# A change to a kernel

A Trainium2 kernel in raw Bass. Each change is traced through the code before it is run; then its result is given, and at the end why.

## The inputs

From the reference program:

~~~python
D_MODEL = 1024
BATCH = 1
SEQ = 512
DEPTH = 2
HEAD_DIM = 64
GROUP_HEADS = 4
GROUP_WIDTH = GROUP_HEADS * HEAD_DIM
N_GROUPS = 4
D_MIX = N_GROUPS * GROUP_WIDTH
NSA_HEADS = GROUP_HEADS
GDN_HEADS = GROUP_HEADS
MLSTM_HEADS = GROUP_HEADS
CMP_STRIDE = 16
CMP_BLOCK = 2 * CMP_STRIDE
CMP_HIDDEN = 256
SLC_BLOCK = 64
N_SLC = 16
N_LOCAL_SLC = 2
WINDOW = 512
Q_BLOCK = 128
FORCE = 1e6
N_BUCKETS = 32
MAX_DISTANCE = 128
SC_WIDTH = 3
GDN_CONV = 4
GDN_CHUNK = 64
MLSTM_CHUNK = 64
D_FF = 2816
N_SUBLAYERS = 3
EPS = 1e-6
D_IN = sum(s for _, s in IN_LAYOUT)
D_MIX_2 = D_MODEL
D_SGU = D_MIX_2 // 2
SGU_GROUPS = 4
SGU_GROUP_DIM = D_SGU // SGU_GROUPS
CHUNK = 128
D_ATTN = D_MIX_2 - D_SGU
N_HEADS = 4
HEAD_DIM_2 = D_ATTN // N_HEADS // 2
V_HEAD_DIM = 2 * HEAD_DIM_2
ROT_DIM = HEAD_DIM_2 // 4
ROPE_THETA = 500000.0
CONV_WIDTH = 3
D_IN_2 = 2 * D_SGU + 3 * D_ATTN
_first_inputs = second_inputs
_narrow_inputs = second_inputs
_drawn_inputs = setup_inputs
def setup_inputs(seed=0):
    out = dict(first_inputs(seed))
    for name, value in second_inputs(seed + 1).items():
        if name != "x":
            out[name + "_2"] = value
    return out
def setup_inputs(seed=0):
    import zlib
    import numpy as np
    out = dict(_drawn_inputs(seed))
    spreads = {}
    factors = {'q_norm_g': 8.0,
     'k_norm_g': 8.0,
     'gdn_norm_g': 8.0,
     'mlstm_norm_g': 8.0,
     'mix_norm_g': 2.828,
     'lambda_q1_2': 4.917,
     'lambda_k1_2': 3.483}
    for name, (base, spread) in spreads.items():
        noise = np.random.default_rng([zlib.crc32(name.encode()), seed]).standard_normal(out[name].shape)
        drawn = base * np.exp(spread * noise) if base else spread * noise
        out[name] = jnp.asarray(drawn.astype(out[name].dtype))
    for name, factor in factors.items():
        out[name] = (out[name] * factor).astype(out[name].dtype)
    return out
~~~

## The kernel

This version passes the check below. Parts that the changes do not touch are left out, as marked.

~~~python
from contextlib import ExitStack
import numpy as np
import concourse.bass as bass
from concourse import mybir
F32 = mybir.dt.float32
F32R = mybir.dt.float32r
I32 = mybir.dt.int32
ALU = mybir.AluOpType
ACT = mybir.ActivationFunctionType
AX = mybir.AxisListType
P = 128
T = 512
TT = T // P
# ... lines 14 to 85 left out
PA_Q, PA_KS, PA_KW, PA_KC, PA_VC, PA_VSW, PS, PB_B, PB_C, PB_X = 0, 2, 3, 4, 5, 6, 7, 8, 10, 12
PC_Q, PC_K, PC_V, PC_Z, PD_Q, PD_K, PD_V, PD_O = 14, 16, 18, 20, 22, 24, 26, 28
R_I, R_F, R_AL, R_BE = 32, 64, 68, 96
K_BE, K_GC, K_A, K_M, NCOL = 12, 16, 20, 24, 28
H = 4
HD = 64
# ... lines 92 to 108 left out
SCALE_BANK = (2, 3, 4, 7)
ORDER = (PS, PD_V, PD_V + 1, PD_K, PD_Q, PD_K + 1, PD_Q + 1, PA_KC, PD_O, PD_O + 1,
# ... lines 111 to 130 left out
def places():
    at = {}
    def put(p, q, *step):
        at.setdefault((p, q), []).append(step)
# ... lines 135 to 141 left out
        put(5, h, "d_scales", h)
    put(5, 3, "gate_exps")
    for j in range(2):
# ... lines 145 to 150 stand in the diff
    for h, a, b in ((0, (9, 3), (10, 0)), (1, (10, 2), (11, 0)), (2, (15, 3), (16, 3)), (3, (17, 1), (17, 3))):
        put(*a, "d_sum", h)
        put(*b, "d_div", h)
# ... lines 154 to 170 left out
    for i, taps in enumerate((((20, 2), (21, 0), (21, 1), (21, 3)), ((22, 0), (22, 2), (23, 0), (23, 1)),
                              ((23, 3), (24, 0), (24, 2), (25, 0)), ((25, 1), (25, 3), (26, 0), (26, 0)),
                              ((27, 0), (27, 1), (27, 2), (27, 3)), ((28, 0), (28, 0), (28, 1), (28, 2)))):
        for d, (p, q) in enumerate(taps):
# ... lines 175 to 203 left out
def places2():
    at = {}
    def put(p, q, *step):
        at.setdefault((p, q), []).append(step)
# ... lines 208 to 217 left out
    for c, (p, q) in enumerate(((5, 1), (6, 1), (8, 0), (9, 1), (11, 1), (12, 1), (14, 3), (15, 1))):
        put(p, q, "rope", c)
    for h, (p, q) in enumerate(((7, 0), (10, 0), (13, 0), (16, 1))):
# ... lines 221 to 224 left out
    for h, t in enumerate((((13, 2), (13, 3), (14, 1), (14, 2)), ((16, 0), (16, 1), (16, 3), (17, 1)),
# ... lines 226 to 228 left out
    for h, (p, q) in enumerate(((15, 0), (17, 3), (19, 2))):
# ... lines 230 to 236 left out
X_ID, X_ONE, X_BO, X_CM, X_CMT, X_SA, X_CS, X_SG, X_EPS = 0, P, 2 * P, 3 * P, 4 * P, 5 * P, 5 * P + 4, 5 * P + 32, 5 * P + 33
# ... lines 238 to 251 left out
FIRST_COUNTS = {"w_in0": 688, "w_in1": 688, "w_hi": 86, "w_lo": 86, "w_used": 86, "sil": 4, "g_mul": 4, "g_hi": 44,
    "g_lo": 44, "x_new": 24, "x_mid": 16, "ada_in0": 480, "ada_in1": 480, "ada_in2": 96, "ada_in3": 96, "ada_sum": 72,
# ... lines 254 to 260 stand in the diff
    "c_xu": 20, "c_zp": 24, "c_pu": 24, "c_u": 2, "c_uc": 2, "c_w": 2, "c_wc": 2, "c_wp": 3, "c_vn": 8,
    "c_o": 4, "c_od": 4, "c_sp": 3, "c_st": 12, "a_x2": 10, "a_x2h": 2, "a_x2l": 2, "a_v": 15,
    "a_v6": 1, "a_yc": 4, "a_exp": 4, "a_cmp": 9, "a_cv": 8,
# ... lines 264 to 267 left out
SECOND_COUNTS = {"w_in0": 704, "w_in1": 704, "w_hi": 88, "w_lo": 88, "w_used": 88, "sil": 22, "g_mul": 22, "g_hi": 22,
    "g_lo": 22, "x_new": 16, "ada_in0": 16, "ada_in1": 16, "mod_set": 1, "pool": 26, "sumsq": 2, "ms": 4,
    "ln": 12, "rstd": 4, "last_sq": 4, "hf": 32, "h_hi": 32, "h_lo": 32, "pm": 20, "conv_silu": 8, "b_pool": 1,
    "b_cv": 3, "b_ss": 1, "b_rs": 1, "n_sq": 4, "n_ss": 4, "n_rs": 4, "n_out": 4, "d_vt": 4, "d_vd": 4,
# ... lines 272 to 283 left out
def n_mr(k):
    return 6 + k
# ... lines 286 to 399 left out
def build(nc, a, out):
    ctx = ExitStack()
    with ctx:
# ... lines 403 to 405 left out
        def place(name, shape, dt=F32, at=None):
            size = 4 * int(np.prod(shape[1:]))
            if at is None:
                at = top[0]
                top[0] += (size + 31) // 32 * 32
            return nc.alloc_sbuf_tensor_at(name, shape, dt, offset=at)
# ... lines 412 to 453 left out
        acc = place("acc", [P, 2, 2])
        o_cst_end = {"bm": top[0]}
        bm = place("bm", [P, H, T])
# ... lines 457 to 462 stand in the diff
        xin = place("xin", [P, TT, D], at=o_g + 13 * TB)
        ada0 = [place(f"ada0{j}", [P, KT, D], at=at) for j, at in enumerate((o_g + 28 * TB, o_h))]
        o_sq = o_misc - 4 * TB - 3 * TB
        adaw = [place(f"adaw{j}", [P, D], at=at)
                for j, at in enumerate((o_sq, o_ex[0], o_misc - 4 * TB, o_misc - 2 * TB))]
        def pmv(name, tile, shape, dt=F32):
            return place(name, shape, dt, at=o_g + int(tile * TB))
# ... lines 470 to 480 left out
        tH = [pmv(f"tH{i}", t, [P, TT, W2], F32R) for i, t in enumerate((22, 26, 30))]
        tL = [pmv(f"tL{i}", t, [P, TT, W2], F32R) for i, t in enumerate((24, 28, 32))]
        tF = [pmv(f"tF{i}", t, [P, TT, W2]) for i, t in enumerate((24, 28, 32))]
# ... lines 484 to 486 left out
        RW = [pmv(f"RW{i}", t, [P, 4 * TT, P]) for i, t in enumerate((34, 38))]
        HB = [[place("hf11", [P, TT, W2], at=o_ex[0]), pmv("hf21", 42, [P, TT, W2])],
              [pmv("hf12", 16, [P, TT, W2]), pmv("hf22", 20, [P, TT, W2])]]
        far = [pmv(f"far{i}", t, [P, KH, P], F32R) for i, t in enumerate((22, 25))]
        sA, sB = (place(f"sum{i}", [P, 2 * TT, P], at=at) for i, at in enumerate((o_wr, o_wr + KH * WT)))
# ... lines 492 to 510 left out
        MR = gf
# ... lines 512 to 519 left out
        YH = [pmv(f"YH{i}", t, [P, T], F32R) for i, t in enumerate(Y_HIGH)]
        YL = [pmv(f"YL{i}", t, [P, T], F32R) for i, t in enumerate(Y_EARLY)]
# ... lines 522 to 535 left out
        KB = [htv(f"KB{i}", 14 + i, [P, TT, P]) for i in range(2)]
        VB = [htv(f"VB{i}", 10 + i, [P, TT, P]) for i in range(2)]
        KTM = [htv(f"KTM{i}", 8 + i, [P, TT, P]) for i in range(2)]
# ... lines 539 to 544 stand in the diff
        VN = place("VN", [P, H, HD], at=o_misc - 2 * TB)
        X2HL = [pmv(f"X2HL{i}", (PC_Q, PC_Z)[i], [P, 16, 2 * 32], F32R) for i in range(2)]
        o_s = o_misc - 7 * TB
# ... lines 548 to 584 left out
        YH2 = [pmv(f"YH2{i}", t[0], [P, T], F32R)[:, :] for i, t in enumerate(Y2_SPLIT)] + [hH[:, 6, :], hH[:, 7, :]]
        YL2 = [pmv(f"YL2{i}", t[1], [P, T], F32R)[:, :] for i, t in enumerate(Y2_SPLIT)] + [hL[:, 6, :], hL[:, 7, :]]
# ... lines 587 to 599 left out
        RT = acc[:, :, :].rearrange("p a b -> p (a b)")
        ident = cst[:, X_ID:X_ID + P]
        ones = cst[:, X_ONE:X_ONE + P]
# ... lines 603 to 608 stand in the diff
        eps64 = cst[:, X_E64:X_E64 + 1]
        bank = [ctx.enter_context(nc.psum_tensor(f"bank{i}", [P, 512], F32)) for i in range(8)]
        P_OUT = [None] + [bank[b][:, c] for b, c in ((0, HALVES[0]), (1, HALVES[0]), (7, HALVES[0]), (4, HALVES[0]),
# ... lines 612 to 614 left out
        def bc(ap, shape):
            return ap.broadcast_to(shape)
        S = Names()
        layer_sems = []
        names = {}
        def sem(name, layered=True):
            s = ctx.enter_context(nc.semaphore(name))
            if layered:
                layer_sems.append(s)
                names[s.num] = name
            return s
        S.const_in = sem("const_in", False)
        S.x_in = sem("x_in", False)
        S.x_turned = sem("x_turned", False)
        S.x_copied = sem("x_copied", False)
        S.tab_in = sem("tab_in", False)
        S.tab_set = sem("tab_set", False)
        S.bias_ps = sem("bias_ps", False)
        S.bias_sb = sem("bias_sb", False)
        S.bias_out = sem("bias_out", False)
        S.skew_in = sem("skew_in", False)
        S.bm_ps = sem("bm_ps", False)
        S.bm_set = sem("bm_set", False)
        S.cb_set = sem("cb_set", False)
        S.fin = sem("fin", False)
        S.stored = sem("stored", False)
        S.pos_in = sem("pos_in", False)
        S.trig_v = sem("trig_v", False)
        S.trig_a = sem("trig_a", False)
        S.flat = sem("flat", False)
        S.cond = sem("cond", False)
        S.sq0 = sem("sq0")
        S.sq0_used = sem("sq0_used", False)
        S.ada0_done = sem("ada0_done", False)
        S.w_in0 = sem("w_in0")
        S.w_in1 = sem("w_in1")
        S.w_hi = sem("w_hi")
        S.w_lo = sem("w_lo")
        S.w_used = sem("w_used")
        S.sil = sem("sil")
        S.g_mul = sem("g_mul")
        S.g_hi = sem("g_hi")
        S.g_lo = sem("g_lo")
        S.x_new = sem("x_new")
        S.x_mid = sem("x_mid")
        S.x_part = sem("x_part")
        S.r_in0 = sem("r_in0")
        S.r_in1 = sem("r_in1")
        S.r_in = [S.r_in0, S.r_in1]
        S.q_sum = sem("q_sum")
        S.q_hi = sem("q_hi")
        S.q_lo = sem("q_lo")
        S.q_p = sem("q_p")
        S.q_c = sem("q_c")
        S.q_v = sem("q_v")
        S.q_s = sem("q_s")
        S.t_s = sem("t_s")
        S.t_hi = sem("t_hi")
        S.t_lo = sem("t_lo")
        S.t_d = sem("t_d")
        S.c_zero = sem("c_zero")
        S.o_used = sem("o_used")
        S.x_half = sem("x_half")
        S.par_in = sem("par_in", False)
        S.ada_in0 = sem("ada_in0")
        S.ada_in1 = sem("ada_in1")
        S.ada_in2 = sem("ada_in2")
        S.ada_in3 = sem("ada_in3")
        S.ada_sum = sem("ada_sum")
        S.ada_done = sem("ada_done")
        S.mod_set = sem("mod_set")
        S.pool = sem("pool")
        S.sumsq = sem("sumsq")
        S.ms = sem("ms")
        S.ln = sem("ln")
        S.rstd = sem("rstd")
        S.last_sq = sem("last_sq")
        S.half_ps = sem("half_ps")
        S.hf = sem("hf")
        S.h_hi = sem("h_hi")
        S.h_lo = sem("h_lo")
        S.mixc_in0 = sem("mixc_in0")
        S.mixc_in1 = sem("mixc_in1")
        S.mixc_in2 = sem("mixc_in2")
        S.mixc_in3 = sem("mixc_in3")
        S.pm = sem("pm")
        S.cv = sem("cv")
        S.conv_silu = sem("conv_silu")
        S.g_sig = sem("g_sig")
        S.sm_v = sem("sm_v")
        S.sm_a = sem("sm_a")
        S.ar_ps = sem("ar_ps")
        S.colp = sem("colp")
        S.b_pool = sem("b_pool")
        S.b_cv = sem("b_cv")
        S.b_ss = sem("b_ss")
        S.b_rs = sem("b_rs")
        S.n_sq = sem("n_sq")
        S.n_ss = sem("n_ss")
        S.n_rs = sem("n_rs")
# ... lines 715 to 720 stand in the diff
        S.d_one = sem("d_one")
        S.d_s = sem("d_s")
        S.d_wd = sem("d_wd")
        S.d_wt = sem("d_wt")
        S.d_nd = sem("d_nd")
        S.d_post = sem("d_post")
        S.d_sv = sem("d_sv")
        S.o_sq = sem("o_sq")
        S.o_v = sem("o_v")
        S.o_rs = sem("o_rs")
        S.o_t = sem("o_t")
        S.c_kt = sem("c_kt")
        S.c_v1 = sem("c_v1")
        S.c_vt = sem("c_vt")
        S.c_a = sem("c_a")
        S.c_bp = sem("c_bp")
        S.c_gp = sem("c_gp")
        S.c_grp = sem("c_grp")
        S.c_v2 = sem("c_v2")
        S.c_kk = sem("c_kk")
        S.c_kq = sem("c_kq")
        S.c_qd = sem("c_qd")
        S.c_xt = sem("c_xt")
        S.c_nk = sem("c_nk")
        S.c_z = sem("c_z")
        S.c_zc = sem("c_zc")
        S.c_xz = sem("c_xz")
        S.c_xu = sem("c_xu")
        S.c_zp = sem("c_zp")
        S.c_pu = sem("c_pu")
        S.c_u = sem("c_u")
        S.c_uc = sem("c_uc")
        S.c_w = sem("c_w")
        S.c_wc = sem("c_wc")
        S.c_wp = sem("c_wp")
        S.c_vn = sem("c_vn")
        S.c_o = sem("c_o")
        S.c_od = sem("c_od")
        S.c_sp = sem("c_sp")
        S.c_st = sem("c_st")
        S.a_x2 = sem("a_x2")
        S.a_x2h = sem("a_x2h")
        S.a_x2l = sem("a_x2l")
        S.a_v = sem("a_v")
        S.a_v6 = sem("a_v6")
        S.a_yc = sem("a_yc")
        S.a_exp = sem("a_exp")
        S.a_cmp = sem("a_cmp")
        S.a_cv = sem("a_cv")
        S.a_s = sem("a_s")
        S.a_l = sem("a_l")
        S.a_nm = sem("a_nm")
        S.a_e = sem("a_e")
        S.a_t = sem("a_t")
        S.a_tc = sem("a_tc")
        S.a_pv = sem("a_pv")
        S.a_yv = sem("a_yv")
        S.y_hi = sem("y_hi")
        S.y_lo = sem("y_lo")
        S.w_in = [S.w_in0, S.w_in1]
        S.ws_in = S.ada_in0
        S.bs_in = S.ada_in1
        S.ws_set = S.b_pool
        S.lam_v = S.b_cv
        S.lam_ps = S.b_ss
        S.lam_e = S.b_rs
        S.gelu = S.conv_silu
        S.rot_ps = S.c_kt
        S.rot_cos = S.c_qd
        S.rot_sin = S.c_v1
        S.rot_x = S.c_v2
        S.va_t = S.d_vt
        S.va_sb = S.d_vd
        S.vg_t = S.c_vt
        S.vg_sb = S.c_a
        S.mixed = S.c_u
        S.mix_b = S.c_uc
        S.mix_y = S.c_w
        S.s_ps = S.a_s
        S.s_max = S.a_l
        S.s_neg = S.a_nm
        S.s_exp = S.a_e
        S.s_small = S.a_v
        S.s_diff = S.a_cv
# ... lines 805 to 820 left out
        def at(s, n):
            return base[s.num] + n
# ... lines 823 to 826 left out
        def _(sp):
            sp.dma_start(cst[:, :], a["cst"]).then_inc(S.const_in, 16)
            sp.dma_start(xin[:, :, :], a["x"].rearrange("(t p) d -> p t d", p=P)).then_inc(S.x_in, 16)
            sp.dma_start(cond[:, :], bc(a["c"], [P, D])).then_inc(S.const_in, 16)
# ... lines 831 to 853 left out
            def pair(f, q, w, l):
# ... lines 855 to 960 left out
            def layer2(l):
# ... lines 962 to 964 left out
                sp.dma_start(BS[:, :, :], bc(a["sgu_b"][l], [P, 4, P])).then_inc(S.bs_in, 16)
# ... lines 966 to 980 left out
        def _(act):
            def hi(u, count, tiles, n, first=False):
# ... lines 983 to 985 left out
                act.activation(wH[n][:, 0:tiles, :], wR[n][:, 0:tiles, :], ACT.Copy).then_inc(S.w_hi, 1)
            def hi_in(p, tiles):
# ... lines 988 to 990 left out
                act.activation(high[:, 0:tiles, :], wR[p % 2][:, 0:tiles, :], ACT.Copy).then_inc(S.w_hi, 1)
            def hi_third(u, tiles=KT):
                act.wait_ge(S.w_in[0], at(S.w_in[0], 16 * (u // 2 + 1)))
                act.activation(third[0][:, 0:tiles, :], wR[0][:, 0:tiles, :], ACT.Copy).then_inc(S.w_hi, 1)
            def hi_seam(u, i, used=None):
# ... lines 996 to 998 left out
                act.activation(W3[SEAM_W[i]][0][:, 0:KT, :], wR[i % 2][:, 0:KT, :], ACT.Copy).then_inc(S.w_hi, 1)
            def hi_four(u, tiles):
                act.wait_ge(S.w_in[0], at(S.w_in[0], 16 * (u // 2 + 3)))
                act.wait_ge(S.w_used, at(S.w_used, u + 2))
                act.activation(wH[0][:, 0:tiles, :], wR[0][:, 0:tiles, :], ACT.Copy).then_inc(S.w_hi, 1)
# ... lines 1004 to 1012 left out
            def sum_high(f, sub, i):
                t = TPART[i]
                act.wait_ge(S.t_s, at(S.t_s, 4 * f + i + 1))
                if t in (0, 3):
                    act.activation(tH[t][:, :, :], tF[t][:, :, :], ACT.Copy).then_inc(S.t_hi, 1)
# ... lines 1018 to 1029 left out
            def group1(f, q):
                raw_in(f, q)
                act.activation(G1[0], RW[kind(q)][:, 0:2 * TT, :], ACT.Copy).then_inc(S.q_hi, 1)
            def single(f, q, n, slot):
                act.activation(slots[slot][0], RW[kind(q)][:, n * TT:(n + 1) * TT, :], ACT.Copy).then_inc(S.q_hi, 1)
            def group2(f, q):
                act.wait_ge(S.q_sum, of(S.q_sum, f, 4, 0, count(4, 0, q) + 2))
                act.activation(G2[0], sA[:, :, :], ACT.Copy).then_inc(S.q_hi, 1)
            def group3(f, q):
                act.wait_ge(S.q_sum, of(S.q_sum, f, 4, 0, count(4, 0, q) + 4))
                act.activation(G3[0], sB[:, :, :], ACT.Copy).then_inc(S.q_hi, 1)
            def keep_p1(f, q):
                after(f, q, 1)
                act.activation(p1s, P_OUT[1], ACT.Copy).then_inc(S.q_c, 1)
            def g_high(f, q):
                tile = q + 2 - (NC if q >= Q_A else 0)
                act.wait_ge(S.q_v, of(S.q_v, f, 7, 1, n_g(q)))
                act.activation(gHc[:, tile, :], gf[:, :], ACT.Copy).then_inc(S.g_hi, 1)
            def down_high(u, j, half):
# ... lines 1049 to 1051 left out
                act.activation(high, raw[:, 0:KH, :], ACT.Copy).then_inc(S.w_hi, 1)
# ... lines 1053 to 1102 left out
            def ffn(f, sub, ubase, udn, between=None, after=None):
# ... lines 1104 to 1108 left out
                def pair_high(i):
                    act.wait_ge(S.g_mul, at(S.g_mul, 2 * f + i + 1))
                    act.activation(gHc[:, i, :], gf[:, :], ACT.Copy).then_inc(S.g_hi, 1)
# ... lines 1112 to 1161 left out
            def norm(n, sub, u, xnew, start=False, wide=False):
                for e, c in enumerate(HALVES):
# ... lines 1164 to 1181 left out
            def inverse_roots(ns):
                for n in ns:
                    act.wait_ge(S.n_ss, at(S.n_ss, n + 1))
# ... lines 1185 to 1189 left out
                for n in ns:
                    o = bank[NORM_BANK[n]]
                    act.activation(o[:, :], o[:, :], ACT.Exp, scale=-0.5).then_inc(S.n_rs, 1)
# ... lines 1193 to 1205 left out
            def softmax_a(n, h):
                i, b = n // 2, n % 2
                if n:
# ... lines 1209 to 1213 left out
                    act.activation(PTR[h][:, 0:w], bank[6 + h % 2][:, 0:w], ACT.Copy).then_inc(S.a_tc, 1)
# ... lines 1215 to 1221 left out
            def step(name, *k):
                r = slice(R_F, R_F + 8)
                if name == "gates":
                    act.activation(sma[r, :], par[r, C_SMA:C_SMA + 1], ACT.Exp).then_inc(S.sm_a, 1)
                    act.wait_ge(S.sm_v, at(S.sm_v, 2))
# ... lines 1227 to 1229 left out
                elif name == "decay":
                    for p in (slice(0, 12), slice(R_BE, R_BE + 4)):
                        act.activation(pm[p, PS, :], pm[p, PS, :], ACT.Sigmoid).then_inc(S.g_sig, 1)
                    log_exp()
                elif name == "d_scales":
                    h, = k
                    act.wait_ge(S.d_nmp, at(S.d_nmp, h + 1))
                    act.activation(NM[h], bank[SCALE_BANK[h]][:, :], ACT.Copy, scale=-1.0).then_inc(S.d_nm, 1)
                elif name == "gate_exps":
                    act.wait_ge(S.sm_v, at(S.sm_v, n_cols(1)))
                    act.activation(EM[:, :, :], COL[:, :, K_M:K_M + 4], ACT.Exp, scale=-1.0).then_inc(S.sm_a, 1)
                    act.activation(EGC[:, :, :], COL[:, :, K_GC:K_GC + 4], ACT.Exp).then_inc(S.sm_a, 1)
# ... lines 1242 to 1247 stand in the diff
                    act.wait_ge(S.pm, at(S.pm, landed(PD_O + 1)))
                    for j in range(2):
                        act.activation(pm[:, PD_O + j, :], pm[:, PD_O + j, :], ACT.Sigmoid)
# ... lines 1251 to 1271 left out
                elif name == "c_turn":
                    act.wait_ge(S.a_cmp, at(S.a_cmp, 7))
                    act.activation(PCT[:, :, :], bank[5][:, :].rearrange("p (t c) -> p t c", t=TT), ACT.Copy).then_inc(S.a_exp, 1)
# ... lines 1275 to 1286 left out
            def mix_c():
                for p in range(2):
                    act.wait_ge(S.c_vt, at(S.c_vt, p + 1))
                    act.activation(VTM[p][:, :, :], bank[2 + p][:, :].rearrange("p (t c) -> p t c", t=TT),
                                   ACT.Copy).then_inc(S.c_a, 1)
# ... lines 1292 to 1299 left out
                for t in range(TT):
                    mm = act.activation(YA[:, t, :], YA[:, t, :], ACT.Copy, scale=HR[:, 0, t:t + 1])
# ... lines 1302 to 1305 left out
                for h in range(H):
                    act.wait_ge(S.c_xt, at(S.c_xt, h + 1))
                    act.activation(XX[h][:, :, :], bank[TURN_BANK[h]][:, :].rearrange("p (t c) -> p t c", t=TT),
                                   ACT.Copy).then_inc(S.c_a, 1)
                for k in range(1, 7):
                    for h in range(H):
# ... lines 1312 to 1315 left out
                        act.activation(ZZ[h][r, :, c], bank[h][r, :].rearrange("p (t c) -> p t c", t=TT)[:, :, c],
                                       ACT.Copy).then_inc(S.c_zc, 1)
                    if k == 1:
                        log_exp()
                        act.wait_ge(S.b_ss, at(S.b_ss, 1))
                        inverse_root(bank[5][:, :], bank[5][:, :], 1.0 / (2 * P), eps, S.b_rs)
# ... lines 1322 to 1327 left out
                    elif k == 4:
                        act.wait_ge(S.n_out, at(S.n_out, len(HEAD_NORMS) + 2))
# ... lines 1330 to 1335 left out
                for p in range(2):
                    act.wait_ge(S.c_w, at(S.c_w, p + 1))
                    act.activation(WW[p][:, :], bank[2 + p][:, :], ACT.Copy).then_inc(S.c_wc, 1)
                def out_high(u, tiles=NE):
                    hi(U_OUT + u, (U_OUT + u) // 2 + 1, tiles, u % 2)
                for t in range(TT):
                    act.wait_ge(S.c_o, at(S.c_o, t + 1))
                    act.activation(OD[:, t, :], bank[5 + t % 2][:, 0:H * HD], ACT.Copy).then_inc(S.c_od, 1)
# ... lines 1344 to 1347 left out
                for j in range(2):
                    act.wait_ge(S.o_v, at(S.o_v, n_o_y(5 + j)))
                    act.activation(hH[:, j, :], pm[:, PC_Z + j, :], ACT.Copy).then_inc(S.y_hi, 1)
                out_high(9, KT)
            def early_high(i0):
                for i in (i0, i0 + 1):
                    act.activation(YH[i][:, :], pm[:, Y_EARLY[i], :], ACT.Copy).then_inc(S.y_hi, 1)
            def mix_out():
                for m in range(KT - 1):
                    if m == TT - 1:
                        hi_seam(U_UP2, 0)
                    act.wait_ge(S.x_new, at(S.x_new, KT + m + 1))
                    if 3 <= m < KT - 2:
                        act.wait_ge(S.pool, at(S.pool, 2 * (2 * KT - 3) + m - 2))
# ... lines 1362 to 1367 stand in the diff
            begin(0)
            for k in range(KT):
                if k >= 2:
# ... lines 1371 to 1381 left out
            act.activation(BROW[:, 0:512], bank[0][0:H, :], ACT.Copy)
            act.activation(BROW[:, 512:640], bank[1][0:H, 0:P], ACT.Copy)
            for b, c, w in ((2, 0, 512), (3, 512, 512), (4, 1024, 32)):
                mm = act.activation(CROW[:, c:c + w], bank[b][0:H, 0:w], ACT.Copy)
            mm.then_inc(S.bias_sb, 1)
            log_exp()
            def bias_tables():
                for h in range(H):
                    act.wait_ge(S.bm_ps, h + 1)
                    act.activation(bm[:, h, :], bank[4 + h][:, :], ACT.Copy).then_inc(S.bm_set, 1)
# ... lines 1392 to 1412 left out
            def attend(n):
                b = n % 2
                if 2 <= n < 18:
# ... lines 1416 to 1420 left out
                    act.activation(ADT[b][:, 0:w], bank[4][:, 0:w], ACT.Copy).then_inc(S.s_tsb, 1)
# ... lines 1422 to 1430 left out
            def step2(name, *k):
# ... lines 1432 to 1439 left out
                elif name == "v_roots":
                    for g in range(4):
                        act.wait_ge(S.n_ss, at(S.n_ss, g + 1))
# ... lines 1443 to 1445 left out
                    for g in range(4):
                        act.activation(bank[2 + g][:, :], bank[2 + g][:, :], ACT.Exp, scale=-0.5).then_inc(S.n_rs, 1)
                elif name == "v_turn":
                    for g in range(4):
                        act.wait_ge(S.vg_t, at(S.vg_t, g + 1))
                        act.activation(VG[g][:, :, :], bank[2 + g][:, :].rearrange("p (t c) -> p t c", t=TT),
                                       ACT.Copy).then_inc(S.vg_sb, 1)
                elif name == "values":
                    h, = k
                    act.wait_ge(S.va_t, at(S.va_t, h + 1))
                    act.activation(VA[h], bank[7][:, :].rearrange("p (t c) -> p t c", t=TT), ACT.Copy).then_inc(S.va_sb, 1)
# ... lines 1457 to 1472 left out
            def y_high(i):
                act.activation(YH2[i], pm[:, Y2_TILES[i], :], ACT.Copy).then_inc(S.y_hi, 1)
# ... lines 1475 to 1477 left out
            def out_high(m):
                act.wait_ge(S.w_in[m % 2], at(S.w_in[m % 2], 16 * ((V_OUT + m) // 2 + 1)))
                act.wait_ge(S.w_used, at(S.w_used, V_OUT + OUT2_FREED[m]))
                act.activation(W4[OUT2_W[m]][0][:, 0:KT, :], wR[m % 2][:, 0:KT, :], ACT.Copy).then_inc(S.w_hi, 1)
# ... lines 1482 to 1560 left out
        def _(dve):
# ... lines 1562 to 1570 left out
            def lo_third(u, tiles=KT):
                dve.wait_ge(S.w_hi, at(S.w_hi, u + 1))
                dve.tensor_tensor(third[1][:, 0:tiles, :], wR[0][:, 0:tiles, :], third[0][:, 0:tiles, :].bitcast(F32),
                                  ALU.subtract).then_inc(S.w_lo, 1)
            def lo(u, tiles, n):
                dve.wait_ge(S.w_hi, at(S.w_hi, u + 1))
                dve.tensor_tensor(wL[n][:, 0:tiles, :], wR[n][:, 0:tiles, :], wH[n][:, 0:tiles, :].bitcast(F32),
                                  ALU.subtract).then_inc(S.w_lo, 1)
            def lo_in(p, tiles):
                dve.wait_ge(S.w_hi, at(S.w_hi, U_IN + p + 1))
                high, low = ((wH[0], wL[0]), (wH[1], wL[1]), third)[buffer(p)]
                dve.tensor_tensor(low[:, 0:tiles, :], wR[p % 2][:, 0:tiles, :], high[:, 0:tiles, :].bitcast(F32),
                                  ALU.subtract).then_inc(S.w_lo, 1)
# ... lines 1584 to 1593 left out
            def sum_low(f, sub, i):
# ... lines 1595 to 1598 left out
                if t in (0, 3):
                    dve.tensor_tensor(tL[t][:, :, :], tF[t][:, :, :], tH[t][:, :, :].bitcast(F32), ALU.subtract).then_inc(S.t_lo, 1)
# ... lines 1601 to 1618 left out
            def split(f, q, name, w, raw):
                dve.wait_ge(S.q_hi, of(S.q_hi, f, 4, 3, n_split(name, q)))
                dve.tensor_tensor(w[1], raw, w[0].bitcast(F32), ALU.subtract).then_inc(S.q_lo, 1)
# ... lines 1622 to 1640 left out
            def g_low(f, q):
                tile = q + 2 - (NC if q >= Q_A else 0)
                dve.wait_ge(S.g_hi, at(S.g_hi, FT * f + q + 3))
                dve.tensor_tensor(gLc[:, tile, :], gf[:, :], gHc[:, tile, :].bitcast(F32), ALU.subtract).then_inc(S.g_lo, 1)
            def down_low(u, j, half):
# ... lines 1646 to 1648 left out
                dve.tensor_tensor(low, raw[:, 0:KH, :], high.bitcast(F32), ALU.subtract).then_inc(S.w_lo, 1)
# ... lines 1650 to 1707 left out
            def ffn(f, sub, n, ubase, udn, gates, ahead, part, rest=None):
                def pair_out(i, b):
# ... lines 1710 to 1715 left out
                    dve.tensor_tensor(gLc[:, i, :], gf[:, :], gHc[:, i, :].bitcast(F32), ALU.subtract).then_inc(S.g_lo, 1)
# ... lines 1717 to 1765 left out
            def lo_seam(u, i):
                dve.wait_ge(S.w_hi, at(S.w_hi, u + i + 1))
                high, low = W3[SEAM_W[i]]
                dve.tensor_tensor(low[:, 0:KT, :], wR[i % 2][:, 0:KT, :], high[:, 0:KT, :].bitcast(F32),
                                  ALU.subtract).then_inc(S.w_lo, 1)
# ... lines 1771 to 1810 left out
            def norm(n, sub, u, last=None, wide=None):
# ... lines 1812 to 1817 left out
                def low(e, k):
                    c = HALVES[e]
                    dve.wait_ge(S.h_hi, at(S.h_hi, 2 * KT * n + KT * e + k + 1))
                    dve.scalar_tensor_tensor(hL[:, k, c], full(e, k), mod[:, 3 * sub * KT + k:3 * sub * KT + k + 1],
                                             hH[:, k, c].bitcast(F32), ALU.add, ALU.subtract).then_inc(S.h_lo, 1)
                if wide is not None:
                    s = 3 * sub * KT
                    dve.tensor_tensor(shd[:, :], mod[:, s + TT:s + KT], mod[:, s:s + TT], ALU.subtract).then_inc(S.t_d, 1)
# ... lines 1826 to 1846 left out
            def blocks(j):
# ... lines 1848 to 1850 left out
                dve.wait_ge(S.pm, at(S.pm, landed(PA_KC)))
# ... lines 1852 to 1858 left out
            def blocks_lo(j):
                dve.wait_ge(S.a_x2h, at(S.a_x2h, j + 1))
                dve.tensor_tensor(X2HL[j][:, :, 32:64], X2[:, :, :], X2HL[j][:, :, 0:32].bitcast(F32),
                                  ALU.subtract).then_inc(S.a_x2l, 1)
            def norm_out(n):
                tile = HEAD_NORMS[n][0]
                dve.wait_ge(S.n_rs, at(S.n_rs, n + 1))
                y = pm[:, tile, :]
                o = bank[NORM_BANK[n]]
                if tile < PS:
                    g = C_QG if tile < PA_KS else C_KG
                    if tile == PA_KS:
                        for to, src in ((slice(HD, P), slice(0, HD)), (slice(0, HD), slice(HD, P))):
                            dve.scalar_tensor_tensor(pm[to, PA_KW, :], y[src, :], par[src, g:g + 1], o[src, :],
                                                     ALU.mult, ALU.mult).then_inc(S.n_swap, 1)
                        dve.wait_ge(S.n_swap, at(S.n_swap, 2))
                    dve.scalar_tensor_tensor(y, y, col(g), o[:, :], ALU.mult, ALU.mult).then_inc(S.n_out, 1)
                else:
                    dve.tensor_tensor(y, y, o[:, :], ALU.mult).then_inc(S.n_out, 1)
            def hid():
# ... lines 1879 to 1883 left out
                dve.tensor_tensor(HID[:, :, :], HID[:, :, :], bc(HIC[:, :].unsqueeze(2), [P, 4, 32]), ALU.add).then_inc(S.a_v, 1)
# ... lines 1885 to 1945 left out
            def head_scale(n, od):
                dve.wait_ge(S.o_rs, at(S.o_rs, n + 1))
                o = od[:, :, :].rearrange("p t (h d) -> p (t h) d", h=H)
                dve.tensor_tensor(o, o, bc(HR[:, :, :].rearrange("p t h -> p (t h)").unsqueeze(2), [P, TT * H, HD]),
# ... lines 1950 to 1955 left out
            def numden(h):
# ... lines 1957 to 1967 left out
                dve.tensor_tensor(ODD[:, :, h * HD:(h + 1) * HD], nd[:, :, 0:HD],
                                  bc(DD[:, :, 1:2], [P, TT, HD]), ALU.mult).then_inc(S.d_post, 1)
            def diagonal(u):
# ... lines 1971 to 1973 left out
                dve.tensor_tensor(WD[:, u % 2, :], NM[h][:, j * P:(j + 1) * P], causalT, ALU.add).then_inc(S.d_wd, 1)
            def scores_d(u):
                h, j = unit_d(u)
                if u == 0:
                    dve.wait_ge(S.d_nm, at(S.d_nm, H))
# ... lines 1979 to 1988 left out
            def combine(i):
# ... lines 1990 to 2000 left out
                cc = lambda b: bc(CF[:, 4 * b:4 * b + 4].unsqueeze(2), [P, H, HD])
# ... lines 2002 to 2025 left out
            def step(name, *k):
                r = slice(R_F, R_F + 8)
                z = pm[r, PS, :]
                if name == "gates":
                    dve.wait_ge(S.pm, at(S.pm, landed(PS)))
                    dve.tensor_scalar(z, z, par[r, C_SMB:C_SMB + 1], cst[r, X_SG:X_SG + 1], ALU.add, ALU.mult).then_inc(S.sm_v, 1)
                    dve.wait_ge(S.sm_v, at(S.sm_v, 1))
                    dve.scalar_tensor_tensor(smt[r, :], z, -1.0, z, ALU.mult, ALU.max).then_inc(S.sm_v, 1)
                elif name == "decay":
                    dve.wait_ge(S.sm_a, at(S.sm_a, 3))
                    dve.scalar_tensor_tensor(z, z, 0.0, smt[r, :], ALU.max, ALU.add).then_inc(S.sm_v, 1)
                    dve.wait_ge(S.sm_v, at(S.sm_v, 3))
                    dve.tensor_scalar(smt[r, :], z, sma[r, :], -1.0, ALU.mult, ALU.mult).then_inc(S.sm_v, 1)
                    dve.wait_ge(S.sm_v, at(S.sm_v, 4))
                    dve.wait_ge(S.mixc_in1, at(S.mixc_in1, 16))
                    dve.tensor_tensor_scan(z, RS[r, :], smt[r, :], 0.0, ALU.mult, ALU.add).then_inc(S.sm_v, 1)
                elif name == "d_values":
                    for p in range(2):
                        dve.wait_ge(S.d_vt, at(S.d_vt, p + 1))
                        dve.tensor_copy(VD[:, :, 2 * p:2 * p + 2, 0:HD],
                                        bank[2 + p][:, :].rearrange("p (t h d) -> p t h d", t=TT, h=2)).then_inc(S.d_vd, 1)
                elif name == "d_running":
                    dve.wait_ge(S.ar_ps, at(S.ar_ps, 1))
# ... lines 2049 to 2054 stand in the diff
                elif name == "gate_exps":
                    dve.wait_ge(S.sm_v, at(S.sm_v, n_cols(1)))
                    dve.tensor_scalar(NGC[:, :, :], COL[:, :, K_GC:K_GC + 4], -1.0, None, ALU.mult)
                    dve.wait_ge(S.sm_a, at(S.sm_a, n_egc(2)))
                    dve.tensor_tensor(BG[:, :, :], COL[:, :, K_BE:K_BE + 4], EGC[:, :, :], ALU.mult).then_inc(S.sm_v, 1)
# ... lines 2060 to 2134 left out
            def mix_c():
# ... lines 2136 to 2139 left out
                for p in range(2):
                    dve.wait_ge(S.c_bp, at(S.c_bp, p + 1))
# ... lines 2142 to 2145 left out
                dve.wait_ge(S.sm_v, at(S.sm_v, n_bg(1)))
# ... lines 2147 to 2150 left out
                def scaled_k(h):
                    dve.tensor_tensor(KB[h // 2][:, :, cols(h)], KTM[h // 2][:, :, cols(h)], bc(BG[:, :, h:h + 1], [P, TT, HD]),
                                      ALU.mult).then_inc(S.c_v1, 1)
                def scaled_v(h):
                    dve.tensor_tensor(VB[h // 2][:, :, cols(h)], VTM[h // 2][:, :, cols(h)],
                                      bc(COL[:, :, K_BE + h:K_BE + h + 1], [P, TT, HD]), ALU.mult).then_inc(S.c_v1, 1)
# ... lines 2157 to 2160 left out
                def first_inverse(h):
                    dve.wait_ge(S.c_v2, at(S.c_v2, n_c_nn(h + 1)))
                    dve.tensor_tensor(PP[h][:, :, :], NN[h][:, :, :], bc(LM[:, 0, :].unsqueeze(1), [P, TT, P]),
# ... lines 2164 to 2186 left out
                def early_low(i0):
                    for n in range(2):
                        i = i0 + n
                        dve.wait_ge(S.y_hi, at(S.y_hi, (3, 5, 1)[i0 // 2] + n))
                        dve.tensor_tensor(YL[i][:, :], pm[:, Y_EARLY[i], :], YH[i][:, :].bitcast(F32), ALU.subtract).then_inc(S.y_lo, 1)
                def level(k, last=False):
                    def changed(ap, s):
                        return ap.rearrange("p t (b s w) -> p (t b) s w", s=2, w=1 << k)[:, :, s, :]
                    for h in range(H):
                        u = 4 * k + h - 4
                        if not last:
                            dve.wait_ge(S.c_xz, at(S.c_xz, u + 1))
                            x = changed(XX[h][:, :, :], 0)
                            dve.tensor_tensor(x, x, changed(v4(4 + h % 2), 0), ALU.subtract).then_inc(S.c_xu, 1)
# ... lines 2201 to 2206 left out
                        else:
                            x = changed(PP[h][:, :, :], 1)
                            dve.tensor_tensor(x, x, changed(v4(6 + h % 2), 1), ALU.subtract).then_inc(S.c_pu, 1)
                for k in range(1, 7):
                    level(k, k == 6)
                    if k == 1:
# ... lines 2213 to 2219 left out
                        dve.wait_ge(S.b_rs, at(S.b_rs, 1))
                        for j in range(2):
                            y = pm[:, PB_B + j, :]
                            dve.scalar_tensor_tensor(y, y, col(C_MIXB + j), bank[5][:, :], ALU.mult, ALU.mult).then_inc(S.n_out, 1)
# ... lines 2224 to 2234 left out
                def values(t):
                    for p in range(2):
                        v = VN[:, 2 * p:2 * p + 2, :].rearrange("p h d -> p (h d)")
                        if t:
                            dve.tensor_tensor(v, UU[p][:, t, :], bank[4][:, p * P:(p + 1) * P],
                                              ALU.subtract).then_inc(S.c_vn, 1)
# ... lines 2241 to 2278 left out
                for j in range(2):
                    dve.wait_ge(S.y_hi, at(S.y_hi, NE + j + 1))
                    dve.tensor_tensor(hH[:, 2 + j, :], pm[:, PC_Z + j, :], hH[:, j, :].bitcast(F32), ALU.subtract).then_inc(S.y_lo, 1)
# ... lines 2282 to 2448 left out
            def y_scale(h):
                dve.wait_ge(S.o_rs, at(S.o_rs, h + 1))
                o = YD[:, :, h * P:(h + 1) * P]
                dve.tensor_tensor(o, o, bc(HR2[:, :, h:h + 1], [P, TT, P]), ALU.mult).then_inc(S.o_v, 1)
# ... lines 2453 to 2609 left out
        def _(pool):
# ... lines 2611 to 2754 left out
            def y_low(i):
                pool.wait_ge(S.y_hi, at(S.y_hi, i + 1))
                pool.tensor_tensor(YL2[i], pm[:, Y2_TILES[i], :], YH2[i].bitcast(F32), ALU.subtract).then_inc(S.y_lo, 1)
            def layer2(l):
                square_sum(-KT, 0)
                pool.wait_ge(S.ws_in, at(S.ws_in, 16))
                pool.tensor_tensor(WS[:, :, :], WS[:, :, :], bc(tri.unsqueeze(1), [P, 4, P]), ALU.mult).then_inc(S.ws_set, 1)
                for g in range(4):
                    pool.wait_ge(S.gelu, at(S.gelu, g + 1))
                    pool.tensor_tensor(SQ2[g], pm[:, QV + g, :], pm[:, QV + g, :], ALU.mult).then_inc(S.n_sq, 1)
# ... lines 2765 to 2783 left out
        def _(pe):
# ... lines 2785 to 2883 left out
                def half(o, w, k0, start):
                    wh, wl = w
                    for k in range(TT):
                        r = k0 + k
                        pe.matmul(o, wh[:, k, :], hH[:, r, :], start=start and k == 0, stop=False)
                        pe.matmul(o, wl[:, k, :], hH[:, r, :], start=False, stop=False)
                        mm = pe.matmul(o, wh[:, k, :], hL[:, r, :], start=False, stop=not start and k == TT - 1)
                    return mm
# ... lines 2892 to 3049 left out
            def head_sum(n):
                pe.wait_ge(S.n_sq, at(S.n_sq, n + 1))
                for e in range(2):
                    mm = pe.matmul(bank[NORM_BANK[n]][half(e), :], heads[half(e), half(e)], NSQ[n][half(e), :], start=True, stop=True)
                mm.then_inc(S.n_ss, 1)
            def turn_tiles(b, src, sem):
                for t in range(TT):
                    mm = pe.transpose(bank[b][:, t * P:(t + 1) * P], src(t), ident)
# ... lines 3058 to 3062 left out
            def half(h):
                return slice(h % 2 * HD, (h % 2 + 1) * HD)
            def numden(h):
                pe.wait_ge(S.d_sv, at(S.d_sv, 2 * TT * (h // 2 + 1) - 1 + h % 2))
                if h == 0:
                    pe.wait_ge(S.d_nm, at(S.d_nm, 2))
                    pe.wait_ge(S.d_vd, at(S.d_vd, 2))
# ... lines 3070 to 3077 left out
            def scores_d(u):
# ... lines 3079 to 3081 left out
                if u == 0:
                    pe.wait_ge(S.sm_v, at(S.sm_v, n_cols(1)))
                    pe.wait_ge(S.d_nm, at(S.d_nm, H))
# ... lines 3085 to 3104 left out
            def attention_a(n, h):
# ... lines 3106 to 3109 left out
                if n < 2 * TT and h % 2 == 0:
                    if u == 0:
                        pe.wait_ge(S.n_out, at(S.n_out, N_A))
# ... lines 3113 to 3118 left out
                if n:
# ... lines 3120 to 3123 left out
                    for t in range(i + 1):
                        mm = pe.transpose(bank[6 + h % 2][:, t * P:(t + 1) * P], LL[b][:, h, t * P:(t + 1) * P], ident)
# ... lines 3126 to 3128 left out
            def step(name, *k):
                if name == "d_values":
                    pe.wait_ge(S.pm, at(S.pm, landed(PD_V + 1)))
                    for p in range(2):
                        turn_tiles(2 + p, lambda t: pm[:, PD_V + p, t * P:(t + 1) * P], S.d_vt)
                elif name == "d_running":
                    pe.wait_ge(S.g_sig, at(S.g_sig, 2))
                    pe.wait_ge(S.sm_v, at(S.sm_v, 5))
                    pe.matmul(bank[7][0:4, :], cst[:, X_SA:X_SA + 4], pm[:, PS, :], start=True, stop=True).then_inc(S.ar_ps, 1)
                elif name == "columns":
                    t, = k
                    pe.wait_ge(S.sm_v, at(S.sm_v, n_mr(1)))
                    c = bank[6][:, t * NCOL:(t + 1) * NCOL]
                    pe.matmul(c, pm[:, PS, t * P:(t + 1) * P], cst[:, X_CS:X_CS + NCOL], start=True, stop=False)
                    mm = pe.matmul(c, MR[0:4, t * P:(t + 1) * P], cst[0:4, X_MS:X_MS + NCOL], start=False, stop=True)
                    if t == TT - 1:
                        mm.then_inc(S.colp, 1)
# ... lines 3146 to 3153 stand in the diff
                    numden(*k)
                elif name == "norm":
                    n, = k
                    if n == 0:
                        pe.wait_ge(S.d_nm, at(S.d_nm, H))
                    else:
                        pe.wait_ge(S.n_out, at(S.n_out, n))
# ... lines 3161 to 3163 left out
                elif name == "a_values":
                    pe.wait_ge(S.n_out, at(S.n_out, N_A))
# ... lines 3166 to 3236 left out
            def mix_c():
                pe.wait_ge(S.conv_silu, at(S.conv_silu, 4))
                pe.wait_ge(S.a_l, at(S.a_l, 8 * H))
                for p in range(2):
# ... lines 3241 to 3261 stand in the diff
                pe.wait_ge(S.c_v1, at(S.c_v1, n_c_kbt(2)))
                pe.wait_ge(S.n_out, at(S.n_out, N_A + 4))
                def by_key(p, b0, r, sem):
# ... lines 3265 to 3294 left out
                def square(k, h, last):
# ... lines 3296 to 3304 left out
                    if k == 2 and h == 1:
                        pe.wait_ge(S.n_out, at(S.n_out, len(HEAD_NORMS) + 2))
# ... lines 3307 to 3321 left out
                def decay_rows(p):
                    r = R_AL + 2 * p
                    for e in range(2):
                        mm = pe.matmul(bank[4 + p][half(e), :], bc(ident[:, r + e:r + e + 1], [P, HD]), pm[:, PS, :],
# ... lines 3326 to 3527 left out
            def step2(name, *k):
# ... lines 3529 to 3531 left out
                elif name == "v_sums":
                    for g in range(4):
                        pe.wait_ge(S.n_sq, at(S.n_sq, g + 1))
                        pe.matmul(bank[2 + g][:, :], ones, SQ2[g], start=True, stop=True).then_inc(S.n_ss, 1)
                elif name == "v_turn":
                    for g in range(4):
                        pe.wait_ge(S.n_out, at(S.n_out, g + 1))
# ... lines 3539 to 3820 left out
~~~

## The check

Each version is built for the chip and then run in the instruction-level simulator with its race detector on. The run must end, and the outputs must be finite and agree with the reference within bounds. A version can fail by a data race, a semaphore race, a deadlock, NaN or inf, wrong values, a read of memory that it has not written, or a refusal by the build. The simulator fills memory that was never written with NaN and refuses most reads of bytes that still belong to an earlier tile.

## Change 1, to the kernel above

~~~diff
--- before.py
+++ after.py
@@ -145,6 +145,7 @@
         put(8 + j, 0, "blocks", j)
         put(8 + j, 2, "blocks_lo", j)
     put(11, 0, "d_gate")
+    put(12, 1, "ps_split")
     for u in range(16):
         p, q = (6, 7, 8, 9, 10, 11, 13, 15)[u // 2], 1 + 2 * (u % 2)
         put(p, q, "d", u)
@@ -254,7 +255,7 @@
     "ada_done": 36, "mod_set": 10, "pool": 30, "sumsq": 3, "ms": 6, "ln": 18, "rstd": 6, "last_sq": 6, "hf": 48,
     "h_hi": 48, "h_lo": 48, "mixc_in0": 16, "mixc_in1": 16, "mixc_in2": 16, "mixc_in3": 16, "pm": 28, "cv": 24,
     "conv_silu": 6, "g_sig": 2, "sm_v": 9, "sm_a": 5, "ar_ps": 1, "colp": 1, "b_pool": 6, "b_cv": 6, "b_ss": 1,
-    "b_rs": 1, "n_sq": 7, "n_ss": 7, "n_rs": 7, "n_swap": 2, "n_out": 9, "d_nmp": 4, "d_nm": 4, "d_vt": 2, "d_vd": 2,
+    "b_rs": 1, "n_sq": 7, "n_ss": 7, "n_rs": 7, "n_swap": 2, "n_out": 9, "d_nmp": 4, "mr_hl": 2, "ps_hi": 1, "ps_lo": 1, "d_nm": 4, "d_vt": 2, "d_vd": 2,
     "d_one": 1, "d_s": 16, "d_wd": 16, "d_wt": 28, "d_nd": 4, "d_post": 16, "d_sv": 16, "o_sq": 3, "o_v": 12,
     "o_rs": 3, "o_t": 6, "c_kt": 2, "c_v1": 12, "c_vt": 2, "c_a": 24, "c_bp": 2, "c_gp": 2, "c_grp": 4,
     "c_v2": 20, "c_kk": 4, "c_kq": 4, "c_qd": 3, "c_xt": 4, "c_nk": 20, "c_z": 24, "c_zc": 24, "c_xz": 20,
@@ -457,6 +458,7 @@
         o_cst_end["cb"] = top[0]
         cb = place("cb", [P, TT, H, 32])
         tab = place("tab", [NB + 1, H])
+        identR = place("identR", [P, P], F32R)
         assert top[0] <= nc.sbuf_usable_end - 64, top[0] - nc.sbuf_usable_end
         pm = place("pm", [P, 2 * FT, T], at=o_g)
         ht = place("ht", [P, 2 * KT, T], at=o_h)
@@ -539,6 +541,7 @@
         VTM = [pmv(f"VTM{i}", PA_KS + i, [P, TT, P]) for i in range(2)]
         EGP = [pmv(f"EGP{i}", PA_KC + i, [P, T]) for i in range(2)]
         KBT = [pmv(f"KBT{i}", PC_V + i, [P, T]) for i in range(2)]
+        PSL, PSH = (pmv(f"PS{n}", PA_KC + i, [P, T], F32R) for i, n in enumerate("LH"))
         UU = VTM
         WW = [pmv(f"WW{i}", PC_K + i, [P, T]) for i in range(2)]
         SSt = place("SSt", [P, 2, 2, P], at=o_misc - 4 * TB)
@@ -603,6 +606,7 @@
         heads = cst[:, X_BO:X_BO + P]
         causal = cst[:, X_CM:X_CM + P]
         causalT = cst[:, X_CMT:X_CMT + P]
+        causalR = causalT.bitcast(F32R)
         tri = cst[:, X_TRI:X_TRI + P]
         rot = cst[:, X_ROT:X_ROT + P]
         eps = cst[:, X_EPS:X_EPS + 1]
@@ -715,6 +719,9 @@
         S.n_out = sem("n_out")
         S.n_swap = sem("n_swap")
         S.d_nmp = sem("d_nmp")
+        S.mr_hl = sem("mr_hl")
+        S.ps_hi = sem("ps_hi")
+        S.ps_lo = sem("ps_lo")
         S.d_nm = sem("d_nm")
         S.d_vt = sem("d_vt")
         S.d_vd = sem("d_vd")
@@ -1242,6 +1249,9 @@
                 elif name == "blocks":
                     act.wait_ge(S.a_x2, at(S.a_x2, 5 * k[0] + 5))
                     act.activation(X2HL[k[0]][:, :, 0:32], X2[:, :, :], ACT.Copy).then_inc(S.a_x2h, 1)
+                elif name == "ps_split":
+                    act.wait_ge(S.sm_v, at(S.sm_v, 5))
+                    act.activation(PSH[:, :], pm[:, PS, :], ACT.Copy).then_inc(S.ps_hi, 1)
                 elif name == "d":
                     weights_d(*k)
                 elif name == "d_gate":
@@ -1362,6 +1372,8 @@
                     act.activation(late_square(m), xT[:, m, :], ACT.Square).then_inc(S.sq0, 1)
             act.wait_ge(S.const_in, 32)
             act.activation(cond[:, :], cond[:, :], ACT.Silu).then_inc(S.cond, 1)
+            act.activation(identR[:, :], ident, ACT.Copy)
+            act.activation(causalR, causalT, ACT.Copy)
             for k in range(KT):
                 act.wait_ge(S.x_turned, k + 1)
                 act.activation(xT[:, k, :], bank[k][:, :], ACT.Copy).then_inc(S.x_copied, 1)
@@ -2049,6 +2061,13 @@
                     dve.tensor_copy(AR[0:4, :], bank[7][0:4, :]).then_inc(S.sm_v, 1)
                     dve.wait_ge(S.sm_v, at(S.sm_v, n_ar(1)))
                     dve.tensor_tensor_scan(MR[0:4, :], AR[0:4, :], AR[0:4, :], 0.0, ALU.max, ALU.max).then_inc(S.sm_v, 1)
+                    dve.wait_ge(S.sm_v, at(S.sm_v, n_mr(1)))
+                    dve.tensor_copy(PSH[0:4, :], MR[0:4, :]).then_inc(S.mr_hl, 1)
+                    dve.wait_ge(S.mr_hl, at(S.mr_hl, 1))
+                    dve.tensor_tensor(PSL[0:4, :], MR[0:4, :], PSH[0:4, :].bitcast(F32), ALU.subtract).then_inc(S.mr_hl, 1)
+                elif name == "ps_split":
+                    dve.wait_ge(S.ps_hi, at(S.ps_hi, 1))
+                    dve.tensor_tensor(PSL[:, :], pm[:, PS, :], PSH[:, :].bitcast(F32), ALU.subtract).then_inc(S.ps_lo, 1)
                 elif name == "columns" and k[0] == TT - 1:
                     dve.wait_ge(S.colp, at(S.colp, 1))
                     dve.tensor_copy(COL[:, :, :], bank[6][:, 0:TT * NCOL].rearrange("p (t c) -> p t c", t=TT)).then_inc(S.sm_v, 1)
@@ -3146,8 +3165,10 @@
                 elif name == "d_scales":
                     h, = k
                     pe.wait_ge(S.d_vd, at(S.d_vd, 2))
-                    pe.matmul(bank[SCALE_BANK[h]][:, :], bc(ident[0:4, h:h + 1], [4, P]), MR[0:4, :], start=True,
-                              stop=True).then_inc(S.d_nmp, 1)
+                    pe.wait_ge(S.mr_hl, at(S.mr_hl, 2))
+                    row = bc(identR[0:4, h:h + 1], [4, P])
+                    pe.matmul(bank[SCALE_BANK[h]][:, :], row, PSH[0:4, :], start=True, stop=False)
+                    pe.matmul(bank[SCALE_BANK[h]][:, :], row, PSL[0:4, :], start=False, stop=True).then_inc(S.d_nmp, 1)
                 elif name == "d":
                     scores_d(*k)
                 elif name == "d_sum":
@@ -3241,21 +3262,22 @@
                     turn_tiles(2 + p, lambda t: pm[:, PC_V + p, t * P:(t + 1) * P], S.c_vt)
                 pe.wait_ge(S.a_yv, at(S.a_yv, n_a_y(TT - 1)))
                 pe.wait_ge(S.a_yc, at(S.a_yc, 3))
+                pe.wait_ge(S.ps_lo, at(S.ps_lo, 1))
                 for p in range(2):
                     r = R_BE + 2 * p
-                    for e in range(2):
-                        mm = pe.matmul(bank[4 + p][half(e), :], bc(ident[:, r + e:r + e + 1], [P, HD]), pm[:, PS, :],
-                                       start=True, stop=True)
-                    mm.then_inc(S.c_bp, 1)
+                    pair = bc(identR[:, r:r + 2].unsqueeze(2), [P, 2, HD])
+                    pe.matmul(bank[4 + p][:, :], pair, PSH[:, :], start=True, stop=False)
+                    pe.matmul(bank[4 + p][:, :], pair, PSL[:, :], start=False, stop=True).then_inc(S.c_bp, 1)
                 pe.wait_ge(S.n_out, at(S.n_out, N_A + 2))
                 for p in range(2):
                     turn_tiles(p, lambda t: pm[:, PC_K + p, t * P:(t + 1) * P], S.c_kt)
                 pe.wait_ge(S.c_v1, at(S.c_v1, n_c_ktc(2)))
                 pe.wait_ge(S.c_a, at(S.c_a, n_c_vtc(2)))
                 def decays(h):
-                    pe.matmul(bank[h][:, :], bc(ident[:, R_AL + h:R_AL + h + 1], [P, P]), pm[:, PS, :], start=True,
-                              stop=False)
-                    pe.matmul(bank[h][:, :], ident, bc(causalT.unsqueeze(1), [P, TT, P]), start=False,
+                    row = bc(identR[:, R_AL + h:R_AL + h + 1], [P, P])
+                    pe.matmul(bank[h][:, :], row, PSH[:, :], start=True, stop=False)
+                    pe.matmul(bank[h][:, :], row, PSL[:, :], start=False, stop=False)
+                    pe.matmul(bank[h][:, :], identR[:, :], bc(causalR.unsqueeze(1), [P, TT, P]), start=False,
                               stop=True).then_inc(S.c_grp, 1)
                 for h in range(2):
                     decays(h)
~~~

### Trace

1. Hunks in order.
- `places`: `put(12, 1, "ps_split")`.
- `FIRST_COUNTS`: `mr_hl` 2, `ps_hi` 1, `ps_lo` 1.
- Storage: `identR`, [128,128] F32R, 512 bytes per partition.
- `PSL`, `PSH`: F32R views of pm tiles 4 and 5, 2 KiB each.
- `causalR`: F32R bitcast of `causalT`.
- Three new layered semaphores.
- ACT: the `ps_split` copy to `PSH`, and start-up copies to `identR` and `causalR`.
- DVE: MR split in `d_running`, low half in `ps_split`.
- PE `d_scales`: two F32R products into banks 2, 3, 4, 7.
- PE `mix_c`: the beta rows (banks 4, 5) and `decays` use high and low halves.

2. Does `mr_hl` add up? In `d_running`, DVE takes `sm_v` from 5 to 6 with AR and to 7 with MR. The added `at(S.sm_v, n_mr(1))` is 6+1 = 7. `tensor_copy(PSH[0:4])` gives `mr_hl` 1, DVE waits for 1, then the subtract gives 2. The constant is 2. PE waits for 2 in each of h = 0, 1, 2, 3. No `sm_v` increment is added, so columns stay at 8 and BG at 9, matching the constant 9. The chain closes.

3. Do `d_scales` reads collide with the projection into tile 4? `d_scales` sits at (5, h). `ORDER` is PS, PD_V, PD_V+1, PD_K, PD_Q, PD_K+1, PD_Q+1, PA_KC, so tile 4 is index 7. Its evacuation waits on PE matmuls issued after those of pass 5. The Trainium skill (TensorE: Matmul & The Clock Gate) states that MATMULs start and complete in program order, so PE has finished reading `PSL[0:4]` before that write. Tile 5: `FIRST_COUNTS` gives `pm` 28 for tile numbers 0 to 29, and `norm_out` fills PA_KW by swapping, so tile 5 may be unprojected. The lines that would name another user of tile 5 are left out.

4. Does the early MR split land on old data still needed? DVE in `gates` waited for `landed(PS)`, which follows this layer's first projection on PE; PE reads from the preceding FFN precede it. Nothing printed places a live operand in tiles 4 or 5 during passes 1 to 5.

5. Is `pm[:, PS, :]` final when `ps_split` reads it? ACT waits for `sm_v` 5, the scan over rows 64 to 71. Rows 0 to 11 and 96 to 99 are written by ACT's own Sigmoids, signalled on `g_sig`, and `sm_v` 5 does not cover them. Could this be an unordered read after write? PE's `d_running` waits `g_sig` 2, raises `ar_ps`, DVE waits for that and raises `sm_v` 6, 7 and, via columns, 8. ACT's `gate_exps` at (5,3) waits `n_cols(1)`, which is after MR. At (12,1) ACT therefore already knows that both Sigmoids finished. That suspicion closes. No printed step later writes the PS tile before `mix_c`.

6. Is the old content of tiles 4 and 5 dead at (12,1)? `blocks` is at (8,0) and (9,0), `blocks_lo` at (8,2) and (9,2). ACT's `blocks(1)` waits `a_x2` 10, so all ten DVE writes of X2 are done. DVE writes `PSL` after its own block steps. If X2 itself were in tile 5, the last DVE read is at (9,2), and only ACT/DVE exchanges in passes 10 to 12 would order it. The placements of X2, HID, PCT and related tensors are left out; no printed placement conflicts.

7. `ps_split` handshakes: ACT writes all of `PSH`, `ps_hi` 1; DVE waits, writes all of `PSL`, `ps_lo` 1; PE waits `ps_lo` 1 in `mix_c` before the beta rows. That wait also covers `PSH` through DVE. All 128 rows of both halves are written under those names before the K=128 reads. ACT and DVE reach position (12,1) without needing each other's later step, so no cycle appears.

8. `EGP` shares tiles 4 and 5. It is fed by `decay_rows`, which keeps reading fp32 `pm[:, PS, :]` and signals `c_gp`. It would overwrite `PSL` or `PSH` before `decays(2)` or `decays(3)` only if `decay_rows` were issued earlier. The printed code issues `decays(0)` and `decays(1)` before defining `by_key`, `square` and, later still, `decay_rows`. The calls for heads 2 and 3 are left out, but the inverse needs the decays before squaring, and `c_gp` completion implies that earlier matmuls finished.

9. Beta shapes: `identR[:, r:r+2].unsqueeze(2)` widens to [128, 2, 64], 128 stationary columns. Column e*64+d selects row r+e. For p=0, r=96: partitions 0..63 receive row 96, 64..127 row 97, the same as the removed `half(e)` pair. For p=1 the rows are 98 and 99. Output is 512 fp32, one bank. The start product clears bits over all four quadrants, the second accumulates and stops; `c_bp` still rises once per p, to 2.

10. Decays: high with `start=True`, low with neither flag, mask last with `stop=True`, so `c_grp` stays at one per head. `d_scales` uses [4,128] by [4,512] likewise, `d_nmp` total 4. Both operands of every new product are F32R. Is the low half enough? One high rounding plus a rounded residual times an exact 1 keeps close to fp32. The mask's zeros are exact in F32R; rounding of a large negative entry leaves it large.

11. Who writes `identR` and `causalR`? ACT, after `const_in` 32 (both DMAs, 16 each). The in-place copy reads and writes the same elements. PE has many later waits on ACT, first `x_copied`, raised by later ACT instructions. The Trainium skill (PSUM — Partial Sum Buffer) calls the ScalarE queue strict FIFO and says that engine-attached increments fire on completion. The copies into `BROW` and `CROW`, with only the last signalled, rely on the same completion order. Any early reader of `causalT` in the bias set-up is in left-out lines.

12. Space: `identR` adds 512 bytes ahead of the `top[0]` assertion; the total cannot be formed. Semaphores stay below the 256 on the core, of which some are reserved. `SECOND_COUNTS` shows `n_out` followed by `d_vt` without `d_nmp` or `d_nm`, so names used only in the first layer kind are allowed to be absent.

13. Weighing: no certain fault was found. The riskiest new access is `PSH` in tile 5, live from (12,1) into `mix_c`; the waits `a_x2` 10, `ps_hi` and `ps_lo` close its printed side. Hidden tenants of tiles 4 and 5 and the 512 bytes are the residual risks. The forecast is a pass.

Verdict before the run: it passes the check (chance of passing: 77 in 100).

### Result

The version was refused by the build.

~~~text
AssertionError: matmul: the stationary operand (lhsT) lowers to [[128, 128], [1, 2], [0, 64]], which must be a [K, M] pattern with exactly one free dimension (got 3 dims including the partition dim); slice or rearrange lhsT so its free dims merge (the compiler back end: "RHS AP can only have one free dimension")
  line 2802, in build: @block.tensor
  line 3507, in _: layer1(l)
  line 3496, in layer1: mix_c()
  line 3269, in mix_c: pe.matmul(bank[4 + p][:, :], pair, PSH[:, :], start=True, stop=False)
~~~

## Why change 1 failed

Another version passed the same check. Against the failing version (the hunks that bear on the fault; 4 others are left out):

~~~diff
--- before.py
+++ after.py
@@ -3262,22 +3262,23 @@
                     turn_tiles(2 + p, lambda t: pm[:, PC_V + p, t * P:(t + 1) * P], S.c_vt)
                 pe.wait_ge(S.a_yv, at(S.a_yv, n_a_y(TT - 1)))
                 pe.wait_ge(S.a_yc, at(S.a_yc, 3))
-                pe.wait_ge(S.ps_lo, at(S.ps_lo, 1))
                 for p in range(2):
                     r = R_BE + 2 * p
-                    pair = bc(identR[:, r:r + 2].unsqueeze(2), [P, 2, HD])
-                    pe.matmul(bank[4 + p][:, :], pair, PSH[:, :], start=True, stop=False)
-                    pe.matmul(bank[4 + p][:, :], pair, PSL[:, :], start=False, stop=True).then_inc(S.c_bp, 1)
+                    for e in range(2):
+                        mm = pe.matmul(bank[4 + p][half(e), :], bc(ident[:, r + e:r + e + 1], [P, HD]), pm[:, PS, :],
+                                       start=True, stop=True)
+                    mm.then_inc(S.c_bp, 1)
                 pe.wait_ge(S.n_out, at(S.n_out, N_A + 2))
                 for p in range(2):
                     turn_tiles(p, lambda t: pm[:, PC_K + p, t * P:(t + 1) * P], S.c_kt)
                 pe.wait_ge(S.c_v1, at(S.c_v1, n_c_ktc(2)))
                 pe.wait_ge(S.c_a, at(S.c_a, n_c_vtc(2)))
+                pe.wait_ge(S.ps_lo, at(S.ps_lo, 1))
                 def decays(h):
                     row = bc(identR[:, R_AL + h:R_AL + h + 1], [P, P])
                     pe.matmul(bank[h][:, :], row, PSH[:, :], start=True, stop=False)
                     pe.matmul(bank[h][:, :], row, PSL[:, :], start=False, stop=False)
-                    pe.matmul(bank[h][:, :], identR[:, :], bc(causalR.unsqueeze(1), [P, TT, P]), start=False,
+                    pe.matmul(bank[h][:, :], identR[:, :], bc(causalR[:, :].unsqueeze(1), [P, TT, P]), start=False,
                               stop=True).then_inc(S.c_grp, 1)
                 for h in range(2):
                     decays(h)
~~~

The added line `pair = bc(identR[:, r:r + 2].unsqueeze(2), [P, 2, HD])` makes a stationary operand that takes two columns and repeats each 64 times. `identR` has 128 elements per row, so the pattern is `[[128, 128], [1, 2], [0, 64]]`: one partition dimension and two free dimensions. Steps 1 and 0 cannot merge into one step, because the address advances only after each 64 repeats.

The deciding rule comes from the message: lhsT must have exactly one free dimension. The builder stops at `pe.matmul(bank[4 + p][:, :], pair, PSH[:, :], start=True, stop=False)`, the first product that uses `pair`. Having the right 128 columns in total does not help.

The printed hunk removes the fault. It restores the loop over `e`, where `bc(ident[:, r + e:r + e + 1], [P, HD])` has a single free dimension of step 0, and writes each half of the bank separately. That is a cure, since the illegal operand is gone, but it gives up the split for these rows and returns to fp32 `ident` and `pm[:, PS, :]`. The one-column `row` broadcasts for `decays` stay, as does the three-dimensional `bc(causalR[:, :].unsqueeze(1), [P, TT, P])`, which is the moving operand, outside the quoted lhsT rule. The change from `causalR` to `causalR[:, :]` plays no part in this message.

On a chip. The build refuses this version, so no program exists and nothing reaches a chip.

The trace in hindsight. Step 9 went wrong. It stood on the failing line and recorded that `identR[:, r:r+2].unsqueeze(2)` "widens to [128, 2, 64], 128 stationary columns", then checked which row each column selects, the output size, the flags and the `c_bp` count, but not how many free dimensions the pattern has. The selection is right; it was assumed that any pattern of 128 elements may be stationary.

Writing out steps and counts would have shown `[1, 2], [0, 64]`, which do not merge. The removed code was a further hint: two calls per bank, each broadcasting one column to `[P, HD]`, where every other printed broadcast stationary operand also has one free dimension.

Step 10 likewise passed the new products on dtype ("Both operands of every new product are F32R") without asking how many free dimensions each stationary operand has. Its `row` operands are in fact one-dimensional in the free direction and remain in the passing version.

Step 3 suggests that tile 5 may be unprojected; PA_KW, which `norm_out` fills by swapping, is tile 3 and tile 5 is PA_VC; this has no bearing on the refusal. Step 8 treats `EGP` as filled from `decay_rows` with `c_gp`; the printed lines do not show that link. Step 11 accepts the in-place `causalR` copy. The passing version writes `causalR[:, :]` in `decays`, but the hunks that would show how `causalR` is made there are left out, and the refusal came before any run could test the in-place copy.

To carry over. When a change merges several matmuls by widening a broadcast lhsT, write its access pattern as step and count pairs and check that all free dimensions merge into one. A correct element order and column count do not establish that.
